# A change to a kernel

A Trainium2 kernel in raw Bass. Each change is traced through the code before it is run; then its result is given, and at the end why.

## The inputs

From the reference program:

~~~python
D_MODEL = 1024
BATCH = 1
SEQ = 256
DEPTH = 1
CHUNK = 64
D_CONV = D_MODEL
CONV_WIDTH = 31
D_SGU = D_MODEL
SGU_BLOCK = 128
SGU_GROUPS = 8
SGU_GROUP_DIM = D_SGU // SGU_GROUPS
D_IN = 2 * D_CONV + 2 * D_SGU + 2 * D_MODEL
SPLITS = (D_CONV, 2 * D_CONV, 2 * D_CONV + 2 * D_SGU, 2 * D_CONV + 2 * D_SGU + D_MODEL)
N_EXPERTS = 32
TOP_K = 4
D_EXPERT = D_MODEL
SWIGLU_LIMIT = 7.0
SWIGLU_ALPHA = 1.702
MOE_BLOCK = 128
LN_EPS = 1e-5
DEEPNORM_ALPHA = float((2 * DEPTH) ** 0.25)
DEEPNORM_BETA = float((8 * DEPTH) ** -0.25)
RET_WIDTH = D_MODEL
RET_HEADS = 8
RET_HEAD_DIM = RET_WIDTH // RET_HEADS
RET_CHUNK = 128
ROPE_BASE = 10000.0
LRU_WIDTH = D_MODEL
LRU_BLOCKS = 8
LRU_BLOCK_DIM = LRU_WIDTH // LRU_BLOCKS
LRU_C = 8.0
CONV_WIDTH_2 = 4
MIX_WIDTH = RET_WIDTH + LRU_WIDTH
IN_SPLITS = (RET_WIDTH, 2 * RET_WIDTH, 3 * RET_WIDTH, 4 * RET_WIDTH, 4 * RET_WIDTH + LRU_WIDTH)
IN_WIDTH = 4 * RET_WIDTH + 2 * LRU_WIDTH
NORM_EPS = 1e-6
DEPTH_3 = 2
N_MIXERS = 2
def setup_inputs(seed=0):
    out = dict(first_inputs(seed))
    for name, value in second_inputs(seed + 1).items():
        if name != "x":
            out[name + "_2"] = value
    for name, value in third_inputs(seed + 2).items():
        if name != "x":
            out[name + "_3"] = value
    return out
def setup_inputs(seed=0):
    import zlib
    import numpy as np
    out = dict(_drawn_inputs(seed))
    spreads = {}
    factors = {'b_in': 6.262,
     'conv_b': 8.0,
     'ln_a_g': 7.749,
     'ln_a_b': 8.0,
     'b_a': 8.0,
     'ln_v_g': 8.0,
     'ln_v_b': 8.0,
     'b_s': 4.489,
     'b_b': 8.0,
     'b_out': 3.607,
     'b_router': 7.708,
     'b_gu': 5.667,
     'b_dn': 8.0,
     'conv_b_2': 2.85,
     'gate_a_b_2': 33.825,
     'gate_x_b_2': 8.0,
     'gla_norm_3': 5.39,
     'gla_head_gain_3': 37.019,
     's5_norm_3': 48.888,
     's5_lam_re_3': 64.0,
     's5_lam_im_3': 32.232,
     's5_log_dt_3': 32.832,
     's5_b_re_3': 45.808,
     's5_b_im_3': 45.088,
     's5_c_re_3': 44.368,
     's5_c_im_3': 45.592,
     's5_b_glu_3': 59.282,
     'final_norm_3': 30.79}
    for name, (base, spread) in spreads.items():
        noise = np.random.default_rng([zlib.crc32(name.encode()), seed]).standard_normal(out[name].shape)
        drawn = base * np.exp(spread * noise) if base else spread * noise
        out[name] = __import__('jax').numpy.asarray(drawn.astype(out[name].dtype))
    for name, factor in factors.items():
        out[name] = (out[name] * factor).astype(out[name].dtype)
    return out
~~~

## The kernel

This version passes the check below. Parts that the changes do not touch are left out, as marked.

~~~python
from contextlib import ExitStack
import numpy as np
import concourse.bass as bass
from concourse import mybir
F32 = mybir.dt.float32
I32 = mybir.dt.int32
U32 = mybir.dt.uint32
ALU = mybir.AluOpType
ACT = mybir.ActivationFunctionType
P = 128
T = 256
TT = T // P
D = 1024
KT = D // P
# ... lines 15 to 17 left out
ROW = TT * D
CONV1, CONV2 = 31, 4
NE, TOPK = 32, 4
BLK = 64
XBLK = 32
XMAX = (T - BLK) // XBLK
ALPHA = float(2 ** 0.25)
# ... lines 25 to 31 stand in the diff
INV_2PI = 0.15915494309189535
HALF_PI = 1.5707963
C_ID, C_TRI, C_SLOT = 0, 128, 256
C_E = C_SLOT + 4 * P
C_T = C_E + NE
# ... lines 37 to 40 left out
R_C, R_AV, R_AG, R_CB, R_BS = 0, 8, 16, 24, 32
# ... lines 42 to 137 left out
def build(nc, A, out):
# ... lines 139 to 156 left out
    with ExitStack() as ctx:
# ... lines 158 to 163 left out
        BIG = sb("BIG", [P, 10 * ROW])
        X = sb("X", [P, TT, D])[:]
        K = sb("K", [P, C_N])
# ... lines 167 to 169 left out
        VE = sb("VE", [P, TT])
        SD = sb("SD", [P, TT])
# ... lines 172 to 174 left out
        HVE = sb("HVE", [P, 16])
        HSD = sb("HSD", [P, 16])
# ... lines 177 to 180 left out
        MISC = sb("MISC", [P, 6 * P])
        LS = sb("LS", [P, 6, KT])
        DC4 = sb("DC4", [P, GLA_H, T // GLA_C])
        PS = ctx.enter_context(nc.psum_tensor("PS", [P, 8, CH], F32))
        def flat(i, n=1):
            return BIG[:, i * ROW:(i + n) * ROW]
        def row(i):
            return flat(i).rearrange("p (t d) -> p t d", t=TT)
        def col(i, n=1):
            return flat(i, n).rearrange("p (k t) -> p k t", t=T)
        def half(i, h):
            return BIG[:, i * ROW + h * D:i * ROW + (h + 1) * D]
        ident = K[:, C_ID:C_ID + P]
# ... lines 194 to 202 left out
        var_ready, std_ready = sem("var_ready"), sem("std_ready")
        S = {}
        def ev(name):
            if name not in S:
                S[name] = sem(name)
            return S[name]
# ... lines 209 to 216 left out
        def slot(n):
            return W[:, slot_no(n)]
# ... lines 219 to 221 left out
        def wait_unit(eng, name):
            _, _, chunks, c0 = UNIT[name]
            eng.wait_ge(chunk_done, c0 + len(chunks))
# ... lines 225 to 233 left out
        def vector(dve, name):
            n = vec_at[0]
            assert VECTORS[n][0] == name, (VECTORS[n], name)
            vec_at[0] += 1
            dve.wait_ge(v_landed[n % NV], 16 * (n // NV + 1))
            return V[:, n % NV, 0:VECTORS[n][2]]
        def bt(v):
            return v.unsqueeze(1).to_broadcast([P, TT, v.shape[1]])
        norms_in, norms_out, rows_in = [0, 0], [0, 0], [0, 0]
        def norm_scale(dve, src):
# ... lines 244 to 250 left out
            dve.tensor_scalar_add(VE[:], MV[:, :, 1], LN_EPS).then_inc(var_ready, 1)
            norms_in[0] += 1
            root_taken(dve)
        def tile_scale(dve, src, t):
            for h in range(2):
                dve.bn_stats(ST[:, t, 6 * h:6 * h + 6], src[:, t, h * CH:(h + 1) * CH])
# ... lines 257 to 259 left out
            dve.tensor_scalar_add(VE[:, t:t + 1], MV[:, t, 1:2], LN_EPS).then_inc(var_ready, 1)
            norms_in[0] += 1
            norms_out[0] += 1
            dve.wait_ge(std_ready, norms_out[0])
            dve.reciprocal(RS[:, t:t + 1], SD[:, t:t + 1])
            dve.drain()
        def root_taken(dve):
            norms_out[0] += 1
            dve.wait_ge(std_ready, norms_out[0])
            dve.reciprocal(RS[:], SD[:])
            dve.drain()
        def row_in(ins):
            rows_in[0] += 1
            ins.then_inc(ev("row_ready"), 1)
        def rms_scale(dve, dst, src, gain, done):
            for t in range(TT):
                norms_out[0] += 1
                dve.wait_ge(std_ready, norms_out[0])
                dve.reciprocal(RS[:, t:t + 1], SD[:, t:t + 1])
                dve.drain()
                done(dve.scalar_tensor_tensor(dst[:, t, :], src[:, t, :], RS[:, t:t + 1], gain, ALU.mult, ALU.mult))
            dve.drain()
        def act_std(act):
            norms_in[1] += 1
            act.wait_ge(var_ready, norms_in[1])
            act.activation(SD[:], VE[:], ACT.Sqrt).then_inc(std_ready, 1)
        def act_tile_std(act, t):
# ... lines 287 to 299 stand in the diff
                t, h = b // per, b % per
                act.wait_ge(tp_ready, TB[name] + b + 1)
                act.activation(dst[:, 4 * h:4 * h + 4, t * P:(t + 1) * P],
                               PS[:, 4 + (TB[name] + b) % 2, :].rearrange("p (k t) -> p k t", k=4),
                               ACT.Copy).then_inc(tp_copied, 1)
        PERM = BIG[0:1, 7 * ROW + D + 968:7 * ROW + D + 968 + NE].bitcast(I32)
        TABX = MISC[0:1, 2 * P:2 * P + 6 * NE].rearrange("p (j e) -> p j e", j=6).bitcast(I32)
        @block.sync
        def _(sp):
            sp.dma_start(K[:], A["k_const"]).then_inc(const_landed, 16)
            for name, kind, chunks in units:
# ... lines 311 to 336 left out
                c0 = UNIT[name][3]
# ... lines 338 to 345 left out
            for t in range(TT):
                sp.wait_ge(ev("result_ready"), t + 1)
                sp.dma_start(out[0][t * P:(t + 1) * P, :], X[:, t, :]).then_inc(ev("result_stored"), 16)
            sp.wait_ge(ev("result_stored"), 32)
        HT, HT2, HN, AUX, CV, U, VV, GA, GB = 0, 1, 2, 3, 4, 5, 6, 7, 8
# ... lines 351 to 413 left out
        KD = BIG[:, 8 * ROW + 512:8 * ROW + D].rearrange("p (h s) -> p h s", h=4)
# ... lines 415 to 417 left out
        OGT = BIG[:, 2 * ROW:4 * ROW].rearrange("p (k t) -> p k t", t=T)
# ... lines 419 to 423 left out
        U16, Z16, G16 = col(1, 2), col(3, 2), col(5, 2)
        BB = BIG[:, 7 * ROW:9 * ROW].rearrange("p (a g s i) -> p a g s i", a=2, g=S5_G, s=2)
        BRAW = W[:, slot_no(n5 - 5)].rearrange("p k n -> p (k n)").rearrange("p (a g i) -> p a g i", a=4, g=S5_G)
        CT = W[:, slot_no(n5 - 6)].rearrange("p k n -> p (k n)").rearrange("p (a g i) -> p a g i", a=4, g=S5_G)
        B9 = 9 * ROW
        TH2, RR2, LRE, LIM = (MISC[:, 4 * P + 64 * i:4 * P + 64 * i + 64] for i in range(4))
        BD = [a.rearrange("p (h a q s b i) -> p h a q s b i", h=2, a=2, q=2, s=2, b=2)
              for a in (K[:, C_SLOT:C_SLOT + 4 * P], MISC[:, 0:4 * P])]
        BTW = [BIG[:, B9 + 512 * i:B9 + 512 * i + 512].rearrange("p (a m) -> p a m", a=4) for i in range(2)]
        CTW = [TAB2[:, 512 * i:512 * i + 512].rearrange("p (a q b i) -> p a q b i", a=4, q=PAIRS, b=2) for i in range(2)]
        DSK = [BIG[:, B9 + D + P * i:B9 + D + P * i + P] for i in range(2)]
        UX = [BIG[:, B9 + 1280 + T * i:B9 + 1280 + T * i + T].rearrange("p (h n) -> p h n", h=2) for i in range(2)]
        KB = [OW[:, P * i:P * i + P] for i in range(2)]
        iota_n = K[:, C_T:C_T + S5_N]
        free_v = V[:, (len(VECTORS) - 2) % NV, :]
        halves = [BIG[:, 5 * ROW + i * 512:5 * ROW + (i + 1) * 512] for i in range(8)] + \
            [W[:, slot_no(n5 - 5), i] for i in range(8)] + [free_v[:, 0:512], free_v[:, 512:1024]]
        halves = [o.rearrange("p (q n) -> p q n", q=PAIRS) for o in halves]
# ... lines 442 to 448 stand in the diff
            if h:
                eng.wait_ge(unit_free[UNIT[name][0] % 2], UNIT[name][0] // 2 + 1)
            else:
                eng.wait_ge(ev("fill_read"), j // 2 + 1)
        def deinterleaved(a):
            return a.rearrange("p m (n s) -> p m s n", s=2)
# ... lines 455 to 457 left out
        def _(pool):
            pool.wait_ge(ev("mod_copied"), 2)
            for n, (name, off, length) in enumerate(VECTORS):
                src = A[name] if len(A[name].shape) == 1 else A[name][0]
                if n >= NV:
                    pool.wait_ge(v_used, n - NV + 1)
                pool.dma_start(V[:, n % NV, 0:length], src[off:off + length].unsqueeze(0).to_broadcast([P, length])) \
                    .then_inc(v_landed[n % NV], 16)
                if name == "post1_b":
                    pool.wait_ge(ev("x1_ready"), 1)
                    for g in range(2):
                        pool.dma_start(BGU[g * NE:(g + 1) * NE], A["b_gu"][0][:, g * D:(g + 1) * D]) \
# ... lines 470 to 475 left out
                    pool.dma_start(TAB2[:], A["norm_in_g_2"].unsqueeze(0).to_broadcast([P, D])).then_inc(ev("gain_landed"), 16)
                if name == "post2_b":
# ... lines 478 to 480 left out
                    pool.dma_start(WGR, A["gla_w_in_3"][0][:, 5 * D:5 * D + GLA_R].rearrange("(k p) r -> p k r", p=P)) \
# ... lines 482 to 501 left out
            pool.memset(OW[:], 0.0).then_inc(ev("kb_ready"), 1)
            for ct in range(S5_CT):
                b = ct % 2
                pool.wait_ge(ev("s5_kb"), ct + 1)
                pool.tensor_tensor(KB[b], KB[b], DSK[b], ALU.add).then_inc(ev("kb_ready"), 1)
                pool.wait_ge(ev("s5_scanned"), ct + 1)
                if ct >= 2:
                    pool.wait_ge(ev("s5_out"), ct - 1)
                pool.tensor_tensor(PB[b], SCOS[b], SB[b], ALU.mult)
                pool.drain()
                pool.tensor_tensor(SB[b], SSIN[b], SB[b], ALU.mult).then_inc(ev("s5_imag_out"), 1)
        @block.tensor
        def _(pe):
            def dense(name, lhs):
                u, kind, chunks, c0 = UNIT[name]
# ... lines 517 to 519 left out
                if kind == "col":
                    for i in range(len(chunks)):
                        pe.wait_ge(w_landed[slot_no(c0 + i)], load_count(c0 + i))
                    for m in range(4):
                        for i in range(len(chunks)):
                            for k in range(KT):
                                ins = pe.matmul(ps[:, m // 2, (m % 2) * T:(m % 2 + 1) * T],
                                                slot(c0 + i)[:, k, m * P:(m + 1) * P], lhs(i * KT + k), start=i + k == 0,
# ... lines 528 to 530 left out
                for i in range(len(chunks)):
                    n = c0 + i
                    pe.wait_ge(w_landed[slot_no(n)], load_count(n))
                    w = slot(n)
                    last_chunk = i == len(chunks) - 1
                    for t in range(TT):
                        for k in range(KT):
# ... lines 538 to 544 stand in the diff
                for t in range(TT):
                    for i in range(2):
                        if t == 0:
                            pe.wait_ge(w_landed[slot_no(c0 + i)], load_count(c0 + i))
                        w = slot(c0 + i)
                        for k in range(KT):
                            ins = pe.matmul(ps[:, t, :], lhs(i * KT + k)[:, t * P:(t + 1) * P], w[:, k, :],
# ... lines 552 to 557 stand in the diff
                u, _, _, c0 = UNIT[name]
                if t == 0:
                    pe.wait_ge(unit_free[u % 2], u // 2)
                    pe.wait_ge(w_landed[slot_no(c0)], load_count(c0))
                for k in range(KT):
                    ins = pe.matmul(unit_ps(name)[:, t, :], lhs(k)[:, t * P:(t + 1) * P], slot(c0)[:, k, :],
# ... lines 564 to 567 left out
            def mod_rows(name):
                _, _, chunks, c0 = UNIT[name]
# ... lines 570 to 572 left out
                for i in range(len(chunks)):
                    n = c0 + i
                    o = PS[:, 6 + j % 2, i * P:(i + 1) * P]
                    for q in range(4):
                        r = at * KT + 4 * i + q
                        pe.matmul(o[32 * q:32 * q + 32, :], ident[0:48, r:r + 32], BM, start=True, stop=False,
                                  skip_group_check=True)
                    pe.wait_ge(w_landed[slot_no(n)], load_count(n))
                    w = slot(n)
# ... lines 582 to 608 left out
            def row_to_columns(name, t, src):
                for h in range(2):
                    n = TB[name] + 2 * t + h
                    if n >= 2:
                        pe.wait_ge(tp_copied, n - 1)
                    for j in range(4):
                        ins = pe.transpose(PS[:, 4 + n % 2, j * P:(j + 1) * P], src[:, (4 * h + j) * P:(4 * h + j + 1) * P], ident)
                    ins.then_inc(tp_ready, 1)
# ... lines 617 to 634 left out
            lhs = lambda k: hT[:, k, :]
# ... lines 636 to 690 left out
            half_rows_of("wo1", 0, lhs).then_inc(ev("first_rows"), 1)
# ... lines 692 to 893 left out
            pe.wait_ge(std_ready, 8)
            keep_active(0, 6)
            pe.wait_ge(ev("row_ready"), 1)
# ... lines 897 to 978 left out
            dense("gv2", lhs)
            dense("gv3", lhs)
# ... lines 981 to 996 left out
            def turn_head(h):
                pe.wait_ge(ev("og_ready"), h + 1)
                for t in range(TT):
                    n = TB["og"] + 2 * h + t
                    pe.wait_ge(tp_copied, n - 1)
                    for j in range(4):
                        ins = pe.transpose(PS[:, 4 + n % 2, j * P:(j + 1) * P],
                                           OG[t][:, h * GLA_DV + j * P:h * GLA_DV + (j + 1) * P], ident)
                    ins.then_inc(tp_ready, 1)
            for i in range(4):
                dense(f"gz{i}", lhs)
                if i == 1:
                    pe.wait_ge(ev("og_copied"), 2 * GLA_H)
                if i >= 1:
# ... lines 1011 to 1022 stand in the diff
            def fill_half(j, part):
                name, h = fill[j]
                c0 = UNIT[name][3]
                if part == 0:
                    pe.wait_ge(w_landed[slot_no(c0)], load_count(c0))
# ... lines 1028 to 1049 stand in the diff
                pe.wait_ge(ev("s5_stacked"), ct + 1)
                if ct >= 2:
                    pe.wait_ge(ev("s5_in"), ct - 1)
                for h in range(2):
                    for a in range(2):
                        for q2 in range(2):
                            r = slice(64 * q2, 64 * q2 + 64)
                            ins = pe.matmul(PS[:, 2 * b + q2, (2 * h + a) * S5_N:(2 * h + a + 1) * S5_N], BTW[b][r, 2 * h + a, :],
                                            UX[b][r, h, :], start=True, stop=True, skip_group_check=True)
                ins.then_inc(ev("s5_bu_done"), 1)
            def within(ct):
                pe.wait_ge(ev("s5_ctw"), ct + 1)
                if ct == 0:
                    pe.wait_ge(ev("s5_btw"), 2)
                for a in range(2):
                    for q in range(PAIRS):
                        ins = pe.matmul(PS[32 * q:32 * q + 32, 4, 0:32],
                                        BD[ct % 2][:, q // 2, a, q % 2, 1].rearrange("p b i -> p (b i)"),
# ... lines 1068 to 1070 left out
            def direct(ct):
                b = ct % 2
                pe.wait_ge(ev("kb_ready"), ct + 2)
                if ct >= 2:
                    pe.wait_ge(ev("s5_y"), ct - 1)
                pe.matmul(PS[:, 6 + b, 0:S5_N], KB[b], U16[:, ct, 0:S5_N], start=True, stop=False, skip_group_check=True)
                pe.matmul(PS[:, 6 + b, S5_N:T], DSK[b], U16[:, ct, S5_N:T], start=False, stop=False, skip_group_check=True)
            def from_state(ct):
                b = ct % 2
                pe.wait_ge(ev("s5_real_out"), ct + 1)
                for a, x_ in enumerate((PA[b], SA[b])):
                    for q in range(PAIRS):
                        pe.matmul(PS[32 * q:32 * q + 32, 6 + b, S5_N:2 * S5_N], CTW[b][:, a, q].rearrange("p b i -> p (b i)"),
                                  x_[:, q, :], start=False, stop=a == 1, skip_group_check=True)
                    for q in range(PAIRS):
                        ins = pe.matmul(PS[32 * q:32 * q + 32, 6 + b, 1:S5_N], CTW[b][:, 2 + a, q].rearrange("p b i -> p (b i)"),
                                        x_[:, q, 0:S5_N - 1], start=False, stop=a == 1, skip_group_check=True)
                ins.then_inc(ev("s5_out"), 1)
            def gate_part(name, ms, ks):
                u, _, chunks, c0 = UNIT[name]
                ps = unit_ps(name)
                for m in ms:
                    for k in ks:
# ... lines 1094 to 1108 stand in the diff
                if ct + 2 < len(fill):
                    fill_half(ct + 2, 0)
                if ct + 2 < S5_CT:
                    turn_b(ct + 2)
                if ct + 2 < len(fill):
                    fill_half(ct + 2, 1)
                if ct + 2 < S5_CT:
                    drive(ct + 2)
                if ct + 1 < S5_CT:
                    within(ct + 1)
                if ct < S5_CT:
                    direct(ct)
                if ct == S5_CT - 2:
                    u, _, chunks, c0 = UNIT["sg0"]
                    pe.wait_ge(unit_free[u % 2], u // 2)
                    pe.wait_ge(ev("s5_in"), S5_CT)
                    for i in range(2):
                        pe.wait_ge(w_landed[slot_no(c0 + i)], load_count(c0 + i))
                    pe.wait_ge(ev("s5_gelu"), 1)
                    gate_part("sg0", (0, 1), range(S5_EARLY))
                if ct == S5_CT - 1:
                    gate_part("sg0", (2, 3), range(S5_EARLY))
            pe.wait_ge(ev("s5_gelu"), 2)
            gate_part("sg0", range(4), range(S5_EARLY, S5_CT)).then_inc(chunk_done, 2)
            for i in range(1, 4):
                dense(f"sg{i}", lambda k: U16[:, k, :])
            pe.wait_ge(ev("glu_ready"), 4)
            dense("so0", lambda k: G16[:, k, :])
            dense_by_rows("so1", lambda k: G16[:, k, :])
        @block.scalar
        def _(act):
            act.dma_start(PC[:], A["k_params"].rearrange("p (a r) -> p a r", a=5)).then_inc(param_landed, 16)
            act.dma_start(BM, A["b_mod"][0].rearrange("(r q) -> r q", q=P)).then_inc(param_landed, 16)
            act.dma_start(X, A["x"][0].rearrange("(t p) d -> p t d", p=P)).then_inc(x_landed, 16)
# ... lines 1143 to 1148 left out
            def copy_mod(name):
# ... lines 1150 to 1153 left out
                act.activation(MODROW[:, j % 3, :], PS[:, 6 + j % 2, 0:T], ACT.Identity,
                               bias=1.0 if name in ("sc1", "sc2") else 0.0).then_inc(ev("mod_copied"), 1)
# ... lines 1156 to 1160 left out
            for i in range(2):
                name = f"ag{i}"
                wait_unit(act, name)
                for m in range(4):
                    k = 4 * i + m
                    ins = act.activation(sg[:, k, :], unit_ps(name)[:, m // 2, (m % 2) * T:(m % 2 + 1) * T], ACT.Sigmoid,
                                         bias=pcol(R_AG + k))
# ... lines 1168 to 1171 left out
            act.activation(row(VV), row(VV), ACT.Gelu).then_inc(ev("branch_active"), 1)
            act.wait_ge(ev("branch_raw"), 2)
            act.activation(row(U), row(U), ACT.Gelu).then_inc(ev("branch_active"), 1)
            act_std(act)
            act.wait_ge(ev("branch_raw"), 3)
            act.activation(row(GA), row(GA), ACT.Sigmoid).then_inc(ev("branch_active"), 1)
            copy_columns(act, "yb", col(HT))
            act.wait_ge(ev("branch_raw"), 4)
            act.activation(row(GB), row(GB), ACT.Sigmoid).then_inc(ev("branch_active"), 1)
# ... lines 1181 to 1205 left out
            act.activation(LS[:, 1], LS[:, 0], ACT.Ln, bias=1.0).then_inc(ev("lam_ln"), 1)
# ... lines 1207 to 1214 left out
            act.activation(WMT, PS[0:NE, 7, P:P + T].rearrange("p (t s) -> p t s", t=TT), ACT.Copy).then_inc(ev("wmt_ready"), 1)
            def copy_rows(e):
                act.wait_ge(ev("gathered"), e + 1)
                act.activation(XR, PS[:, 3, :], ACT.Copy).then_inc(ev("xr_copied"), 1)
            def extra_block(x):
                act.wait_ge(ev("x_gathered"), x + 1)
                act.activation(XRX, PS[:, 3, 0:T], ACT.Copy).then_inc(ev("x_xr_copied"), 1)
                act.wait_ge(ev("x_gate_clipped"), x + 1)
                act.activation(SG[:, 0:T], GT[:, 0:T], ACT.Sigmoid, scale=1.702).then_inc(ev("x_sig"), 1)
                act.wait_ge(ev("x_act_turned"), x + 1)
                act.activation(ACTTX.rearrange("p (q c) s -> p c q s", c=2),
                               PS[:, 2, 0:T].rearrange("p (c q s) -> p c q s", c=2, q=4), ACT.Copy).then_inc(ev("x_actt_copied"), 1)
# ... lines 1227 to 1233 left out
            def expert(e, last):
                act.wait_ge(ev("gate_clipped"), e + 1)
                act.activation(SG, GT, ACT.Sigmoid, scale=1.702).then_inc(ev("sig_gate"), 1)
# ... lines 1237 to 1240 left out
                act.activation(ACTT.rearrange("p (h c) s -> p c h s", h=2),
                               PS[:, 2, :].rearrange("p (c h s) -> p c h s", c=4, h=2), ACT.Copy).then_inc(ev("actt_copied"), 1)
# ... lines 1243 to 1259 left out
            for g in range(8):
                act.wait_ge(ev("gates_done"), g + 1)
                for j in range(2):
                    n_ = 2 * (g % 4) + j
                    dst = (R2 if g < 4 else I2)[:, n_, :]
                    ins = act.activation(dst, PS[:, 6 + g % 2, j * T:(j + 1) * T], ACT.Sigmoid,
                                         bias=pcol((R_GAB if g < 4 else R_GXB) + n_))
# ... lines 1267 to 1276 left out
            act.activation(R2, R2, ACT.Sqrt, scale=-1.0, bias=1.0).then_inc(ev("mult_ready"), 1)
# ... lines 1278 to 1291 left out
            for h in range(8):
                act.wait_ge(ev("o_done"), h + 1)
                act.activation(O2[:, :, h * P:(h + 1) * P], PS[:, 4 + h % 2, 0:T].rearrange("p (t e) -> p t e", t=TT),
                               ACT.Copy).then_inc(ev("o_copied"), 1)
            act.wait_ge(ev("hvar_ready"), 1)
            act.activation(HSD[:], HVE[:], ACT.Sqrt).then_inc(ev("hstd_ready"), 1)
# ... lines 1298 to 1302 left out
            act.activation(RT, PS[0:GLA_R, 6, 0:T], ACT.Copy).then_inc(ev("r_copied"), 1)
# ... lines 1304 to 1312 left out
            act.activation(BC, BC, ACT.Ln, bias=1.0).then_inc(ev("gate_ln"), 1)
# ... lines 1314 to 1318 left out
            act.activation(TE, BC, ACT.Exp, scale=-1.0).then_inc(ev("expn_ready"), 1)
            for i in range(4):
                wait_unit(act, f"gv{i}")
                free_unit(act.activation(GV[:, :, i * CH:(i + 1) * CH], unit_ps(f"gv{i}"), ACT.Copy), f"gv{i}")
                if i == 1:
                    act.wait_ge(tp_ready, TB["kend"] + 1)
                    act.activation(KR, PS[:, 4 + TB["kend"] % 2, :], ACT.Copy).then_inc(tp_copied, 1)
            for t in range(TT):
                for h in range(GLA_H):
                    act.wait_ge(ev("go_done"), t * GLA_H + h + 1)
                    act.activation(OG[t][:, h * GLA_DV:(h + 1) * GLA_DV], PS[:, t * GLA_H + h, :], ACT.Copy) \
                        .then_inc(ev("og_copied"), 1)
            act.wait_ge(ev("hvar_ready"), 2)
            act.activation(HSD[:, 0:8], HVE[:, 0:8], ACT.Sqrt).then_inc(ev("hstd_ready"), 1)
            def copy_head(h):
                for t in range(TT):
                    n = TB["og"] + 2 * h + t
                    act.wait_ge(tp_ready, n + 1)
                    act.activation(OGT[:, 4 * h:4 * h + 4, t * P:(t + 1) * P],
                                   PS[:, 4 + n % 2, :].rearrange("p (k t) -> p k t", k=4), ACT.Copy).then_inc(tp_copied, 1)
# ... lines 1339 to 1342 left out
                    copy_head(i - 1)
            copy_head(3)
            act.activation(work[0], PC[:, 4, 0:64], ACT.Exp).then_inc(ev("s5_setup"), 1)
            act.wait_ge(ev("turns_ready"), 1)
            act.activation(work[3], work[1], ACT.Exp)
# ... lines 1348 to 1382 stand in the diff
                    ins = act.activation(Z16[:, c, :], src, ACT.Copy)
                if h:
                    free_unit(ins, name)
                else:
                    ins.then_inc(ev("fill_read"), 1)
            def within_copy(ct):
                act.wait_ge(ev("s5_k0"), ct + 1)
                for q in range(PAIRS):
                    r = slice(32 * q, 32 * q + 32)
                    ins = act.activation(KB[ct % 2][r, r], PS[r, 4, 0:32], ACT.Copy)
                ins.then_inc(ev("s5_kb"), 1)
            def spread_b(ct):
                g = ct * PAIRS
                for b in range(2):
                    r = slice(64 * b, 64 * b + 64)
                    for h in range(2):
                        ins = act.activation(BD[ct % 2][r, h, :, :, :, b, :].rearrange("p a q s i -> p a (q s) i"),
                                             BB[r, :, g + 2 * h:g + 2 * h + 2].rearrange("p a q s i -> p a (q s) i"), ACT.Copy)
                ins.then_inc(ev("s5_bd"), 1)
            def stack_u(ct):
                if ct >= 2:
                    act.wait_ge(ev("s5_bu_done"), ct - 1)
                for q in range(PAIRS):
                    for s_ in range(2):
                        r = 64 * (q % 2) + 32 * s_
                        ins = act.activation(UX[ct % 2][r:r + 32, q // 2, :], U16[32 * q:32 * q + 32, ct, s_ * S5_N:(s_ + 1) * S5_N],
                                             ACT.Copy)
                ins.then_inc(ev("s5_stacked"), 1)
            def spread_c(ct):
                for b in range(2):
                    r = slice(64 * b, 64 * b + 64)
                    act.activation(CTW[ct % 2][r, :, :, b, :], CT[r, :, ct * PAIRS:(ct + 1) * PAIRS, :], ACT.Copy)
                act.activation(DSK[ct % 2], ident, ACT.Identity, scale=PC[:, 4, 64 + ct:65 + ct]).then_inc(ev("s5_ctw"), 1)
            def turned_copy(ct):
                act.wait_ge(ev("s5_turned"), ct + 1)
                act.activation(BTW[ct % 2], PS[:, 4, :].rearrange("p (a m) -> p a m", a=4), ACT.Copy).then_inc(ev("s5_btw"), 1)
            def y_out(ct):
                act.wait_ge(ev("s5_out"), ct + 1)
# ... lines 1421 to 1439 stand in the diff
                if ct < S5_CT:
                    within_copy(ct)
                if ct + 2 < S5_CT:
                    spread_b(ct + 2)
# ... lines 1444 to 1456 stand in the diff
            for i in range(4):
                wait_unit(act, f"sg{i}")
                for m in range(4):
                    ins = act.activation(G16[:, 4 * i + m, :], quarter(f"sg{i}")[:, m, :], ACT.Sigmoid, bias=pcol(R_GLU + 4 * i + m))
                free_unit(ins, f"sg{i}")
            act.activation(HSD[:, 0:8], HVE[:, 0:8], ACT.Sqrt)
            act_rms(act, X, row(9))
        @block.vector
        def _(dve):
# ... lines 1466 to 1473 left out
            for q in range(4):
                dve.tensor_copy(SPREAD[:, q, :], ident[:, 32 * q:32 * q + 1].to_broadcast([P, P]))
# ... lines 1476 to 1479 left out
            h1 = row(HN)
            def modulated_norm(dst, src, sc_name, sh_name, done):
                norm_scale(dve, src)
                modulate(dst, src, sc_name, sh_name, done)
            def modulate(dst, src, sc_name, sh_name, done):
                wait_mod(dve, sc_name)
                for t in range(TT):
                    for i in range(2):
                        ins = dve.scalar_tensor_tensor(mod_view(dst[:, t])[:, :, i], mod_view(src[:, t])[:, :, i],
                                                       MV[:, t, 0:1], mod_ps(sc_name)[:, :, i], ALU.subtract, ALU.mult)
# ... lines 1490 to 1817 left out
            dve.tensor_scalar_add(VE[:], MV[:, :, 1], LN_EPS).then_inc(var_ready, 1)
# ... lines 1819 to 1832 left out
            def row_done(ins):
# ... lines 1834 to 1923 left out
            dve.tensor_scalar_add(HVE[:], HMV[:, :, 1], RMS_EPS).then_inc(ev("hvar_ready"), 1)
            dve.wait_ge(ev("hstd_ready"), 1)
            dve.reciprocal(HRS[:], HSD[:])
            dve.drain()
            for j in range(16):
                o = O2[:, j % 2, (j // 2) * P:(j // 2 + 1) * P]
# ... lines 1930 to 1936 stand in the diff
                    for t in range(TT):
                        if i == 1 and t == 0:
                            dve.wait_ge(ev("first_rows"), FIRST_ROWS[name])
                        elif i == 1:
                            wait_unit(dve, f"{name}1")
                        xs = X[:, t, i * CH:(i + 1) * CH]
                        ins = dve.tensor_tensor(xs, xs, unit_ps(f"{name}{i}")[:, t, :], ALU.add)
                        if i == 1:
# ... lines 1945 to 1950 stand in the diff
            rms_scale(dve, X, X, vector(dve, "norm_out_g_2"), row_in)
            dve.sem_inc(v_used, 1)
            rms_scale(dve, row(9), X, vector(dve, "gla_norm_3"), row_done)
            dve.sem_inc(v_used, 1)
            dve.memset(ATT, 0.0)
# ... lines 1956 to 1960 left out
            dve.scalar_tensor_tensor(LA, LA, 0.0, BC, ALU.min, ALU.subtract)
# ... lines 1962 to 1967 left out
            for h in range(GLA_H):
                b = BC[:, h, :].rearrange("p (n c) -> p n c", c=GLA_C)
                ins = dve.tensor_tensor(LA[:, h, :].rearrange("p (n c) -> p n c", c=GLA_C),
                                        b[:, :, GLA_C - 1:GLA_C].to_broadcast([P, 4, GLA_C]), b, ALU.subtract)
# ... lines 1972 to 1984 left out
            ca, cb = slice(0, GLA_C), slice(GLA_C, P)
# ... lines 1986 to 2037 left out
            dve.tensor_tensor(TH, xt, TH, ALU.subtract).then_inc(ev("turns_ready"), 1)
# ... lines 2039 to 2081 left out
            dve.tensor_tensor(CIM, CIM, a_, ALU.subtract)
# ... lines 2083 to 2087 left out
            def over_inputs(a):
                return a.unsqueeze(2).to_broadcast([P, S5_G, S5_I])
            t1 = half(5, 1).rearrange("p (g i) -> p g i", g=S5_G)
            t2 = half(6, 0).rearrange("p (g i) -> p g i", g=S5_G)
# ... lines 2092 to 2098 left out
            dve.tensor_tensor(b0, b0, t2, ALU.subtract)
            dve.scalar_tensor_tensor(b1, b1, -1.0, t1, ALU.mult, ALU.subtract)
# ... lines 2101 to 2107 left out
            dve.tensor_tensor(l1, l1, t2, ALU.subtract)
            dve.drain()
            dve.tensor_tensor(t1, c1_, over_inputs(LIM), ALU.mult)
            dve.tensor_tensor(t2, c0_, over_inputs(LIM), ALU.mult)
            dve.tensor_tensor(CT[:, 2], c0_, over_inputs(LRE), ALU.mult)
            dve.tensor_tensor(CT[:, 3], c1_, over_inputs(LRE), ALU.mult)
            dve.drain()
            dve.tensor_tensor(CT[:, 2], CT[:, 2], t1, ALU.subtract)
# ... lines 2116 to 2123 stand in the diff
                dve.wait_ge(ev("s5_bu_done"), ct + 1)
                dve.wait_ge(ev("s5_trig"), ct + 1)
                bu = PS[:, 2 * b:2 * b + 2, :].rearrange("p l (h a n) -> p h l a n", h=2, a=2)
                bre, bim = bu[:, :, :, 0], bu[:, :, :, 1]
                def by_bank(a):
                    return a.rearrange("p (h l) n -> p h l n", h=2)
                dve.tensor_tensor(by_bank(IC), bre, by_bank(SCOS[b]), ALU.mult)
                dve.tensor_tensor(by_bank(JS), bim, by_bank(SSIN[b]), ALU.mult)
                dve.tensor_tensor(by_bank(JC), bim, by_bank(SCOS[b]), ALU.mult)
                dve.tensor_tensor(by_bank(IS), bre, by_bank(SSIN[b]), ALU.mult).then_inc(ev("s5_in"), 1)
                dve.drain()
# ... lines 2135 to 2148 stand in the diff
                if ct >= 2:
                    dve.wait_ge(ev("s5_out"), ct - 1)
                for q in range(PAIRS):
                    r_ = RR2[:, ct * PAIRS + q:ct * PAIRS + q + 1].to_broadcast([P, S5_N])
                    dve.tensor_tensor_scan(SB[b][:, q, :], r_, JC[:, q, :], 0.0, ALU.mult, ALU.add)
                    ins = dve.tensor_tensor_scan(SA[b][:, q, :], r_, IC[:, q, :], 0.0, ALU.mult, ALU.add)
                ins.then_inc(ev("s5_scanned"), 1)
                dve.drain()
                if ct + 1 < S5_CT:
                    turn_back(ct + 1)
                dve.tensor_tensor(PA[b], SCOS[b], SA[b], ALU.mult)
                dve.drain()
                dve.tensor_tensor(SA[b], SSIN[b], SA[b], ALU.mult).then_inc(ev("s5_prod"), 1)
                if ct + 2 < S5_CT:
                    angles(ct + 2)
                dve.drain()
                dve.wait_ge(ev("s5_imag_out"), ct + 1)
                dve.tensor_tensor(PA[b], PA[b], SB[b], ALU.subtract)
                dve.tensor_tensor(SA[b], SA[b], PB[b], ALU.add).then_inc(ev("s5_real_out"), 1)
            dve.wait_ge(ev("z_silu"), 1)
            dve.tensor_tensor(Z16, U16, Z16, ALU.mult)
            dve.drain()
            for i in range(4):
                u = UNIT[f"sg{i}"][0]
                dve.wait_ge(unit_free[u % 2], u // 2 + 1)
                c = slice(4 * i, 4 * i + 4)
                dve.tensor_tensor(G16[:, c, :], G16[:, c, :], Z16[:, c, :], ALU.mult).then_inc(ev("glu_ready"), 1)
            add_to_x("so")
            rms_scale(dve, X, X, vector(dve, "final_norm_3"), lambda ins: ins.then_inc(ev("result_ready"), 1))
# ... lines 2178 to 2210 left out
def kernel(**inputs):
# ... lines 2212 to 2217 left out
    for name, a in laid.items():
# ... lines 2219 to 2226 left out
        A[name] = nc.dram_tensor(f"in_{name}", a.shape, mybir.dt.from_np(a.dtype), kind="ExternalInput").ap()
# ... lines 2228 to 2231 left out
~~~

## The check

Each version is built for the chip and then run in the instruction-level simulator with its race detector on. The run must end, and the outputs must be finite and agree with the reference within bounds. A version can fail by a data race, a semaphore race, a deadlock, NaN or inf, wrong values, a read of memory that it has not written, or a refusal by the build. The simulator fills memory that was never written with NaN and refuses most reads of bytes that still belong to an earlier tile.

## Change 1, to the kernel above

~~~diff
--- before.py
+++ after.py
@@ -25,7 +25,7 @@
 LN_EPS, RMS_EPS = 1e-5, 1e-6
 GLA_H, GLA_DK, GLA_DV, GLA_C, GLA_R = 4, 128, 512, 64, 16
 GLA_TAU = 16.0
-S5_CT, S5_P, S5_I, S5_G, S5_N, S5_EARLY = 16, 64, 16, 64, 128, 12
+S5_CT, S5_P, S5_I, S5_G, S5_N, S5_EARLY = 16, 64, 16, 64, 128, 13
 PAIRS = 4
 MAGIC = 12582912.0
 TWO_PI = 6.283185
@@ -287,13 +287,15 @@
             norms_in[1] += 1
             act.wait_ge(var_ready, norms_in[1])
             act.activation(SD[:, t:t + 1], VE[:, t:t + 1], ACT.Sqrt).then_inc(std_ready, 1)
+        def act_tile_rms(act, src, unused, t):
+            rows_in[1] += 1
+            act.wait_ge(ev("row_ready"), rows_in[1])
+            act.activation(unused[:, t, :], src[:, t, :], ACT.Square, accum_out=VE[:, t:t + 1])
+            act.drain()
+            act.activation(SD[:, t:t + 1], VE[:, t:t + 1], ACT.Sqrt, scale=1.0 / D, bias=RMS_EPS).then_inc(std_ready, 1)
         def act_rms(act, src, unused):
             for t in range(TT):
-                rows_in[1] += 1
-                act.wait_ge(ev("row_ready"), rows_in[1])
-                act.activation(unused[:, t, :], src[:, t, :], ACT.Square, accum_out=VE[:, t:t + 1])
-                act.drain()
-                act.activation(SD[:, t:t + 1], VE[:, t:t + 1], ACT.Sqrt, scale=1.0 / D, bias=RMS_EPS).then_inc(std_ready, 1)
+                act_tile_rms(act, src, unused, t)
         def copy_columns(act, name, dst, kts=KT):
             per = kts // 4
             for b in range(TT * per):
@@ -442,7 +444,8 @@
         IC, IS, JC, JS = halves[0:4]
         SCOS, SSIN = halves[4:6], halves[6:8]
         SA, SB, PA, PB = halves[8:10], halves[10:12], halves[12:14], halves[14:16]
-        ANG, RND = halves[16], halves[17]
+        ANG, RND = (IS, JS, halves[16]), (IC, JC, halves[17])
+        HS = row(4)
         fill = [(f"su{i}", h) for i in range(4) for h in range(2)] + [(f"sz{i}", h) for i in range(4) for h in range(2)]
         def wait_fill_read(eng, j):
             name, h = fill[j]
@@ -538,7 +541,7 @@
                             ins = pe.matmul(ps[:, t, :], lhs(i * KT + k)[:, t * P:(t + 1) * P], w[:, k, :],
                                             start=i + k == 0, stop=last_chunk and k == KT - 1)
                     ins.then_inc(chunk_done, 1)
-            def dense_by_rows(name, lhs):
+            def dense_by_rows(name, lhs, between=None):
                 u, _, chunks, c0 = UNIT[name]
                 ps = unit_ps(name)
                 pe.wait_ge(unit_free[u % 2], u // 2)
@@ -552,6 +555,8 @@
                                             start=i + k == 0, stop=i == 1 and k == KT - 1)
                         if t == 1:
                             ins.then_inc(chunk_done, 1)
+                        if between and t + i == 1:
+                            between(t)
                     if t == 0:
                         ins.then_inc(ev("first_rows"), 1)
             def half_rows_of(name, t, lhs):
@@ -1011,12 +1016,24 @@
                     turn_head(i - 1)
             turn_head(3)
             columns_ready("og")
+            def turn_b(ct):
+                pe.wait_ge(ev("s5_bd"), ct + 1)
+                if ct >= 1:
+                    pe.wait_ge(ev("s5_btw"), ct)
+                if ct >= 2:
+                    pe.wait_ge(ev("s5_kb"), ct - 1)
+                for h in range(2):
+                    for a in range(2):
+                        ins = pe.transpose(PS[:, 4, (2 * h + a) * P:(2 * h + a + 1) * P],
+                                           BD[ct % 2][:, h, a].rearrange("p q s b i -> p (q s b i)"), ident)
+                ins.then_inc(ev("s5_turned"), 1)
             dense("go0", lambda k: OGT[:, k, :])
-            dense_by_rows("go1", lambda k: OGT[:, k, :])
+            dense_by_rows("go1", lambda k: OGT[:, k, :], turn_b)
             keep_active(6, 4)
+            pe.wait_ge(ev("s5_btw"), 2)
             for t in range(TT):
                 pe.wait_ge(ev("rows_ready"), NORMED["hs"] + t + 1)
-                row_to_columns("hs", t, row(9)[:, t])
+                row_to_columns("hs", t, HS[:, t])
             columns_ready("hs")
             for u in (UNIT["go0"][0], UNIT["go1"][0]):
                 pe.wait_ge(unit_free[u % 2], u // 2 + 1)
@@ -1028,22 +1045,14 @@
                     if j:
                         wait_fill_read(pe, j - 1)
                 m = 2 * h + part
+                bank = 2 if j + part == 0 else 5
                 for k in range(KT):
-                    ins = pe.matmul(PS[:, 5, part * T:(part + 1) * T], slot(c0)[:, k, m * P:(m + 1) * P], lhs(k),
+                    ins = pe.matmul(PS[:, bank, part * T:(part + 1) * T], slot(c0)[:, k, m * P:(m + 1) * P], lhs(k),
                                     start=k == 0, stop=k == KT - 1, skip_group_check=True)
                 if part:
                     ins.then_inc(chunk_done if h else ev("fill_done"), 1)
-            def turn_b(ct):
-                pe.wait_ge(ev("s5_bd"), ct + 1)
-                if ct >= 1:
-                    pe.wait_ge(ev("s5_btw"), ct)
-                if ct >= 2:
-                    pe.wait_ge(ev("s5_kb"), ct - 1)
-                for h in range(2):
-                    for a in range(2):
-                        ins = pe.transpose(PS[:, 4, (2 * h + a) * P:(2 * h + a + 1) * P],
-                                           BD[ct % 2][:, h, a].rearrange("p q s b i -> p (q s b i)"), ident)
-                ins.then_inc(ev("s5_turned"), 1)
+                elif j == 0:
+                    ins.then_inc(ev("fill_done"), 1)
             def drive(ct):
                 b = ct % 2
                 pe.wait_ge(ev("s5_btw"), ct + 1)
@@ -1094,15 +1103,13 @@
                         ins = pe.matmul(ps[:, m // 2, (m % 2) * T:(m % 2 + 1) * T], slot(c0 + k // KT)[:, k % KT, m * P:(m + 1) * P],
                                         U16[:, k, :], start=k == 0 and m % 2 == 0, stop=k == S5_CT - 1, skip_group_check=True)
                 return ins
-            turn_b(0)
             fill_half(0, 0)
             fill_half(0, 1)
-            turn_b(1)
+            drive(0)
             fill_half(1, 0)
             within(0)
+            drive(1)
             fill_half(1, 1)
-            drive(0)
-            drive(1)
             for ct in range(S5_CT + 1):
                 if ct >= 1:
                     from_state(ct - 1)
@@ -1348,35 +1355,35 @@
             act.activation(work[4], TH, ACT.Sin, scale=TWO_PI)
             act.activation(work[5], TH, ACT.Sin, scale=TWO_PI / 2).then_inc(ev("s5_setup"), 1)
             act.activation(HSD[:, 0:8], HVE[:, 0:8], ACT.Sqrt)
-            act_rms(act, X, row(1))
-            copy_columns(act, "hs", col(HT))
-            act.wait_ge(ev("kb_ready"), 1)
-            act.wait_ge(ev("coef_ready"), 1)
             def trig(ct):
                 b = ct % 2
+                ANG_, RND_ = ANG[min(ct, 2)], RND[min(ct, 2)]
                 act.wait_ge(ev("s5_angles"), ct + 1)
-                act.activation(RND, ANG, ACT.Abs)
+                act.activation(RND_, ANG_, ACT.Abs)
                 if ct >= 2:
                     act.wait_ge(ev("s5_prod"), ct - 1)
                     act.wait_ge(ev("s5_imag_out"), ct - 1)
-                act.activation(SSIN[b], ANG, ACT.Sin, scale=TWO_PI)
+                act.activation(SSIN[b], ANG_, ACT.Sin, scale=TWO_PI)
                 act.drain()
-                act.activation(SCOS[b], RND, ACT.Sin, scale=-TWO_PI, bias=HALF_PI).then_inc(ev("s5_trig"), 1)
+                act.activation(SCOS[b], RND_, ACT.Sin, scale=-TWO_PI, bias=HALF_PI).then_inc(ev("s5_trig"), 1)
                 act.drain()
             def rounded(ct):
+                RND_ = RND[min(ct, 2)]
                 for q in range(PAIRS):
-                    act.activation(RND[:, q, :], iota_n, ACT.Identity, bias=MAGIC, scale=TH2[:, ct * PAIRS + q:ct * PAIRS + q + 1])
+                    act.activation(RND_[:, q, :], iota_n, ACT.Identity, bias=MAGIC, scale=TH2[:, ct * PAIRS + q:ct * PAIRS + q + 1])
                 act.drain()
-                act.activation(RND, RND, ACT.Copy, bias=-MAGIC).then_inc(ev("s5_rounded"), 1)
+                act.activation(RND_, RND_, ACT.Copy, bias=-MAGIC).then_inc(ev("s5_rounded"), 1)
             def fill_copy(j):
                 name, h = fill[j]
                 i = int(name[2])
                 if h:
                     wait_unit(act, name)
                 else:
-                    act.wait_ge(ev("fill_done"), j // 2 + 1)
+                    act.wait_ge(ev("fill_done"), j // 2 + 2)
                 src = PS[:, 5, :].rearrange("p (m t) -> p m t", m=2)
                 c = slice(4 * i + 2 * h, 4 * i + 2 * h + 2)
+                if j == 0:
+                    src, c = src[:, 1:2], slice(1, 2)
                 if name[1] == "u":
                     ins = act.activation(U16[:, c, :].rearrange("p m (s n) -> p m s n", s=2), deinterleaved(src), ACT.Copy)
                 else:
@@ -1421,19 +1428,29 @@
                 act.activation(U16[:, ct, :].rearrange("p (n s) -> p s n", s=2),
                                PS[:, 6 + ct % 2, 0:T].rearrange("p (s n) -> p s n", s=2),
                                ACT.Copy if ct < S5_EARLY else ACT.Gelu_apprx_tanh).then_inc(ev("s5_y"), 1)
+            act.wait_ge(ev("kb_ready"), 1)
+            act.wait_ge(ev("coef_ready"), 1)
             spread_b(0)
+            spread_b(1)
             rounded(0)
+            act_tile_rms(act, X, row(1), 0)
             turned_copy(0)
-            spread_b(1)
+            rounded(1)
+            trig(0)
+            turned_copy(1)
+            trig(1)
             spread_c(0)
-            trig(0)
+            act.activation(HSD[:, 0:8], HVE[:, 0:8], ACT.Sqrt)
+            act_tile_rms(act, X, row(1), 1)
+            copy_columns(act, "hs", col(HT))
+            act.wait_ge(ev("fill_done"), 1)
+            act.activation(U16[:, 0:1, :].rearrange("p m (s n) -> p m s n", s=2),
+                           deinterleaved(PS[:, 2, 0:T].rearrange("p (m t) -> p m t", m=1)), ACT.Copy)
+            stack_u(0)
             fill_copy(0)
-            rounded(1)
-            stack_u(0)
-            turned_copy(1)
             stack_u(1)
             for ct in range(S5_CT + 1):
-                if ct + 1 < S5_CT:
+                if 2 <= ct + 1 < S5_CT:
                     trig(ct + 1)
                 if ct + 1 < len(fill):
                     fill_copy(ct + 1)
@@ -1444,13 +1461,13 @@
                     rounded(ct + 2)
                     stack_u(ct + 2)
                     turned_copy(ct + 2)
+                if ct == S5_CT - 2:
+                    spread_c(ct + 1)
+                    act.activation(U16[:, 0:S5_EARLY, :], U16[:, 0:S5_EARLY, :], ACT.Gelu_apprx_tanh).then_inc(ev("s5_gelu"), 1)
                 if ct >= 1:
                     y_out(ct - 1)
-                if ct + 1 < S5_CT:
+                if ct + 1 < S5_CT and ct != S5_CT - 2:
                     spread_c(ct + 1)
-                if ct == S5_CT - 2:
-                    act.drain()
-                    act.activation(U16[:, 0:S5_EARLY, :], U16[:, 0:S5_EARLY, :], ACT.Gelu_apprx_tanh).then_inc(ev("s5_gelu"), 1)
             act.drain()
             act.sem_inc(ev("s5_gelu"), 1)
             act.activation(Z16, Z16, ACT.Silu).then_inc(ev("z_silu"), 1)
@@ -1930,7 +1947,7 @@
                 dve.tensor_scalar(o, o, HMV[:, j, 0:1], HRS[:, j:j + 1], ALU.subtract, ALU.mult)
             dve.drain()
             dve.tensor_tensor(O2, O2, GR, ALU.mult).then_inc(ev("yr_ready"), 1)
-            def add_to_x(name):
+            def add_to_x(name, between=None):
                 for i in range(2):
                     if i == 0:
                         wait_unit(dve, f"{name}0")
@@ -1945,6 +1962,8 @@
                             row_in(ins)
                         elif t == 1:
                             free_unit(ins, f"{name}{i}")
+                        if between and i == 1 and t == 0:
+                            between()
                 dve.drain()
                 dve.sem_inc(unit_free[UNIT[f"{name}1"][0] % 2], 1)
             add_to_x("w2o")
@@ -2116,8 +2135,17 @@
             dve.tensor_tensor(CT[:, 3], CT[:, 3], t2, ALU.add)
             dve.drain()
             dve.sem_inc(ev("coef_ready"), 1)
-            add_to_x("go")
-            rms_scale(dve, row(9), X, vector(dve, "s5_norm_3"), row_done)
+            def angles(ct):
+                dve.wait_ge(ev("s5_rounded"), ct + 1)
+                for q in range(PAIRS):
+                    ins = dve.scalar_tensor_tensor(ANG[min(ct, 2)][:, q, :], iota_n, TH2[:, ct * PAIRS + q:ct * PAIRS + q + 1],
+                                                   RND[min(ct, 2)][:, q, :], ALU.mult, ALU.subtract)
+                ins.then_inc(ev("s5_angles"), 1)
+            def first_angles():
+                angles(0)
+                angles(1)
+            add_to_x("go", first_angles)
+            rms_scale(dve, HS, X, vector(dve, "s5_norm_3"), row_done)
             dve.sem_inc(v_used, 1)
             def turn_back(ct):
                 b = ct % 2
@@ -2135,14 +2163,7 @@
                 dve.tensor_tensor(IC, IC, JS, ALU.add)
                 dve.tensor_tensor(JC, JC, IS, ALU.subtract)
                 dve.drain()
-            def angles(ct):
-                dve.wait_ge(ev("s5_rounded"), ct + 1)
-                for q in range(PAIRS):
-                    ins = dve.scalar_tensor_tensor(ANG[:, q, :], iota_n, TH2[:, ct * PAIRS + q:ct * PAIRS + q + 1],
-                                                   RND[:, q, :], ALU.mult, ALU.subtract)
-                ins.then_inc(ev("s5_angles"), 1)
-            angles(0)
-            angles(1)
+            dve.wait_ge(ev("s5_trig"), 2)
             turn_back(0)
             for ct in range(S5_CT):
                 b = ct % 2
~~~

### Trace

1. Hunks in order.
- S5_EARLY goes from 12 to 13.
- `act_tile_rms` is split out of `act_rms`.
- ANG and RND become tuples over IS/JS/halves[16] and IC/JC/halves[17]. HS = row(4).
- `dense_by_rows` gains `between`. `turn_b` moves up and runs inside go1. `pe.wait_ge(s5_btw, 2)` is added, and HS replaces row(9).
- `fill_half(0, 0)` goes to bank 2 with its own `fill_done` increment.
- The PE start-up order becomes fill, fill, drive(0), fill(1,0), within(0), drive(1), fill(1,1).
- On ACT, `trig` and `rounded` index the tuples, `fill_copy` waits for j // 2 + 2, the start-up list is rewritten, trig(0) and trig(1) are hoisted, and the early Gelu moves and loses its drain.
- On DVE, `add_to_x` gains `between`, `angles` moves, and a wait `s5_trig >= 2` is added.

2. Do the waits around go close a cycle?
- DVE increments `coef_ready`, then enters add_to_x("go"). ACT passes `coef_ready`, then runs spread_b(0), spread_b(1) (`s5_bd` = 2) and rounded(0) (`s5_rounded` = 1).
- In go1, t + i == 1 gives (t=0, i=1) → turn_b(0) and (t=1, i=0) → turn_b(1). `first_rows` is attached to the last t=0 matmul, since turn_b's `ins` is local to it.
- DVE adds i=1, t=0 and signals `row_ready`. It then waits in angles(0) and angles(1) for `s5_rounded` 1 and 2.
- ACT runs act_tile_rms(0), turned_copy(0) (`s5_btw` = 1) and rounded(1) (2). It then runs trig(0), turned_copy(1) and trig(1).
- turn_b(1) needs `s5_btw >= 1`, which is already given. DVE then reaches t=1, and act_tile_rms(1) follows trig(1). There is no cycle. What Pool waits for before `memset(OW)` is partly left out.

3. Does bank 4 clash? columns_ready("og") precedes turn_b(0). turn_b(1) waits for the copy of turn 0. The hs transposes use banks 4 and 5 and come after `pe.wait_ge(ev("s5_btw"), 2)`. That wait closes it.

4. Aliases in row 5.
- halves[0:4] fill row 5: IC at 0, IS at 512, JC at 1024, JS at 1536. t1 = half(5,1) covers JC and JS, and t2 = half(6,0) covers both SCOS halves.
- ACT writes IC and JC only after `coef_ready`, which follows DVE's drain. DVE writes IS and JS itself.
- turn_back(0) overwrites all four. The new `dve.wait_ge(ev("s5_trig"), 2)` precedes it, so both trig calls have read ANG and RND.
- free_v holds the vector at len(VECTORS) - 2. The first write there is now rounded(2), after copy_columns("hs"), hence after the gain was read.

5. HS is row 4 and BTW is in row 9. Moving HS frees row 9 for the early turned_copy. Z16 covers rows 3 and 4, and its first write is fill j=8, after columns_ready("hs"). OGT ends with row 3, so go's operand is untouched. Earlier tenants of row 4 are named in lines left out.

6. Counts of `fill_done`: fill_half(0,0) gives 1, fill_half(0,1) gives 2, and j=2 gives 3. The waits are 1, then 0 // 2 + 2 = 2, then 3, so they match. At the far end j=14 waits for 9: one extra plus eight even fills makes 9.

7. Bank 2. go0 and go1 are both freed before the fills. drive(0) uses banks 0 and 1, and drive(1) uses 2 and 3. drive(1) waits for stack 2, whose ACT instructions come after the copy out of bank 2. fill_half(1,0) writes bank 5 only after `fill_read` 1. No two engines use one of these banks unordered here.

8. Same-engine dependence on ACT in the new start-up list:
~~~
act.activation(U16[:, 0:1, :]..., deinterleaved(PS[:, 2, 0:T]...), ACT.Copy)
stack_u(0)
fill_copy(0)
stack_u(1)
~~~
stack_u(0) skips its wait (ct < 2). Its first activation reads U16[0:32, 0, 0:128], exactly bytes that the instruction in front of it writes. Is there a drain or a wait on that write? The copy has no `then_inc`, nothing stands between the two, and stack_u contains no drain.

9. The second pair: fill_copy(0), with j == 0, writes U16[:, 1:2] and increments `fill_read`, for which ACT does not wait. stack_u(1) then reads U16[32q.., 1, ..] at once, again with no drain and no wait.

10. Did the old order cover this? It was fill_copy(0), rounded(1), stack_u(0), turned_copy(1), stack_u(1). `rounded` contains `act.drain()` between its two steps, so both slices were drained before either was read. In the loop at ct=0, fill_copy(1) writes slices 2 and 3, then rounded(2) drains before stack_u(2). A middle trip (ct=5) likewise has rounded(7) in front of stack_u(7). Only the two new start-up pairs lost the drain, because rounded(1) moved ahead of the hs work.

11. Does FIFO issue order make it safe? ScalarE's queue is in order for issue. The Trainium skill's VectorE page states that same-engine read-after-write is not safe without a semaphore. It reports stale reads on VectorE, and on ScalarE for an accumulator output used as the next scale. The programming rules also say same-engine waits are often required because the pipelines are deep. The kernel keeps to this elsewhere: `rounded`, `trig` and act_tile_rms each drain between write and read. So the pairs of steps 8 and 9 are unordered accesses to the same SBUF bytes.

12. Early Gelu. At ct=14 it covers slices 0..12. y_out(12) ran in trip 13, and trig(15) in trip 14 ends in `act.drain()` before the Gelu. The dropped drain is therefore replaced. y_out(13) writes slice 13, outside the range, and from then on uses Gelu since 13 < S5_EARLY is false. gate_part("sg0") reads k 0..12 after `s5_gelu >= 1`, then 13..15 after 2. `s5_in` 16 needs trig(15), which precedes the Gelu, so there is no deadlock.

13. Row 1 as Square scratch: both tiles are written by ACT and drained inside act_tile_rms before U16 is written. This one is covered.

14. Weighing: semaphores, banks and the row 5 aliases hold. The fault met first is the read of U16 slice 0 by stack_u(0) right behind its undrained write, followed by slice 1 in the same way. It does not depend on another engine's timing. The forecast is a data race reported on U16 in SBUF. The remaining doubt is whether the detector takes ACT's queue order as enough.

Verdict before the run: it fails with a data race (chance of passing: 24 in 100).

### Result

The version failed with a data race.

~~~text
RaceCondition: Single-core race (core 0)
READ(BIG) without proper synchronization with prior op WRITE(BIG) which is Activation instruction #340, but this READ is only synchronized with Activation instructions through #339.
Prior Instruction I-5213 : ACT Activation wait:S[fill_done]>=1 out=[dt.float32@BIG_set+2048:[[20480, 128], [1, 256]]] in=[dt.float32@PS_set+1024:[[4096, 128], [1, 2], [2, 128]], 0, 1, 0] func=ActivationFunctionType.Copy 
Current Instruction I-5214 : ACT Activation out=[dt.float32@BIG_set+19712:[[20480, 32], [1, 128]]] in=[dt.float32@BIG_set+2048:[[20480, 32], [1, 128]], 0, 1, 0] func=ActivationFunctionType.Copy 
~~~

## Trying a fix

Step 8 already found this. I-5213, Activation #340, copies bank 2 into U16 slice 0. I-5214, the first activation of `stack_u(0)`, reads those bytes, synchronized only through #339. Step 9's pair, `fill_copy(0)` and `stack_u(1)`, has the same gap. Each pair needs `act.drain()` between write and read.

~~~diff
--- before.py
+++ after.py
@@ -1447,6 +1447,8 @@
             act.activation(U16[:, 0:1, :].rearrange("p m (s n) -> p m s n", s=2),
                            deinterleaved(PS[:, 2, 0:T].rearrange("p (m t) -> p m t", m=1)), ACT.Copy)
+            act.drain()
             stack_u(0)
             fill_copy(0)
+            act.drain()
             stack_u(1)
             for ct in range(S5_CT + 1):
~~~

The first drain completes the slice 0 copy before `stack_u(0)` reads it, and the second does the same for slice 1 before `stack_u(1)`. A drain waits only for earlier ACT work and changes no count, so it closes no cycle. In the loop, `rounded(ct + 2)` still drains before each later stack. The remaining risk is a second fault in aliases whose lines are left out, such as row 4 or `free_v`, which the first message would have hidden. Chance of passing: 82 in 100.

The patched version failed with a data race.

~~~text
RaceCondition: Single-core race (core 0)
WRITE(TAB2) without proper synchronization with prior op READ(TAB2) which is PE instruction #5768, but this WRITE is only synchronized with PE instructions through #5765.
Prior Instruction I-4283 :  PE Matmult wait:S[s5_real_out]>=14 out=[dt.float32@PS_set+3712:[[4096, 32], [1, 128]]] in=[dt.float32@W_set+6656:[[24576, 128], [1, 128]], dt.float32@TAB2_set+512:[[1024, 128], [1, 32]]] start_tensor_calc=False stop_tensor_calc=False tile_size=(128, 32) tile_position=(0, 0) 
Current Instruction I-5813 : ACT Activation out=[dt.float32@TAB2_set+512:[[1024, 64], [32, 16], [1, 16]]] in=[dt.float32@W_set+960:[[24576, 64], [1024, 4], [1, 64]], 0, 1, 0] func=ActivationFunctionType.Copy 
~~~

### A second try, on top of the first

The run shows the first fault gone; another that it hid now shows. ACT I-5813 writes TAB2 from element 512, which is `CTW[1]`. PE #5768, waiting for `s5_real_out` 14, is a matmul of `from_state(13)` that still reads it; the write is ordered only behind PE #5765. Both use ct % 2 = 1, so the write is `spread_c(15)`. `spread_c` has no wait of its own: `y_out(ct - 1)` in front of it waited for `s5_out` >= ct. The hunk for `ct == S5_CT - 2` put `spread_c(ct + 1)` before `y_out(13)`, so in trip 14 only `s5_out` 13 had been awaited. The repair must supply `s5_out` >= 14 before that call. A wait there keeps the changed order of `spread_c(15)`, Gelu and `y_out(13)`; every other trip still calls `y_out` first.

~~~diff
--- before.py
+++ after.py
@@ -1465,4 +1465,5 @@
                     turned_copy(ct + 2)
                 if ct == S5_CT - 2:
+                    act.wait_ge(ev("s5_out"), ct)
                     spread_c(ct + 1)
                     act.activation(U16[:, 0:S5_EARLY, :], U16[:, 0:S5_EARLY, :], ACT.Gelu_apprx_tanh).then_inc(ev("s5_gelu"), 1)
~~~

With ct = 14 the wait asks for 14 increments, and the fourteenth stands on the last matmul of `from_state(13)`, so `CTW[1]` and `DSK[1]` are free. PE reaches it at the top of its trip 14, before `within(15)` and before any wait for `s5_gelu`; `y_out(13)` waited for the same count, so no cycle is added. The early Gelu remains behind the drain of `trig(15)`. A further hidden fault could lie in the last trips, in the code behind the loop or in left-out lines. Chance of passing: 88 in 100.

The patched version passed the check.

The run confirms that both races are gone in simulation; the patched version was not run on a chip. The patch cures them, but the early Gelu now queues behind the `s5_out` 14 wait. Placing `spread_c(15)` after `y_out(13)` would also do, untested. Neither drain was tested alone. The second cause's "every other trip still calls `y_out` first" is false: trip 0 calls none before `spread_c(1)`, which is harmless at the first fill of `CTW[1]`. The first try put the remaining risk in aliases whose lines are left out. The second fault was a missing wait in printed lines, in trip ct = 14.

## Why change 1 failed

Queue order on ACT does not complete a write: the first message applies this rule. The Trainium skill's VectorE page supports it, calling a same-engine read-after-write unsafe without a semaphore. Its ScalarE measurement is for an accumulator output used as scale, not copy to copy, so stale data on a chip is possible here but not established. Before the change, the drain inside `rounded(1)` covered both slices.

The second rule concerns two engines: the refill of a buffer must be ordered after the last read by the other engine, directly by a wait or through a chain of waits. Before the change, the wait inside `y_out(13)` gave `spread_c(15)` that order.

The trace in hindsight. The forecast was right, by the reported cause. Step 8 decided it; step 10 named the lost protection correctly.

Step 14 is false in "semaphores, banks and the row 5 aliases hold": the second run reported a race on `CTW[1]`, which the first fault had hidden. Step 12 examined the moved lines of trip ct = 14 and missed the overwrite. It looked at the Gelu's input, not at what `spread_c(15)` writes. The patched version waits for that reader and passed.

Step 12's drain argument for the Gelu's input stands. Steps 2 and 5 left parts to unprinted lines. The first result settles step 14's doubt about ACT queue order.

To carry over. When work on one ScalarE or VectorE queue is reordered, list for each write-then-read pair the drain or wait that stood between them, including one inside a helper such as `rounded`. When a buffer refill moves ahead of another call, check whether that call held the wait that ordered the refill after the buffer's last reader.
